# Convolution and spatial mixing block followed by a routed expert layer

A Trainium2 kernel in raw Bass, and a series of changes to it. Each change is traced through the code, then its result is given.

The kernel gives each engine one instruction stream and orders the streams only by counted semaphores. The sync engine loads weight tiles into two `raw` slots, the scalar engine rounds them, the pool engine subtracts the rounded part to leave the remainder, and the tensor engine projects with the high and low parts, while the vector engine does gating, normalisation and routing. Regions of on-chip memory are reused: `tails`, for instance, lies in region `Q_LO`, and five transfers from it raise `tails_out` before the vector engine goes on. Tokens are then sorted into expert slots of 128 rows, gathered from `h_rows`, run through 16 experts in one pass or five, and stored to `y_rows`. A closing loop over five token blocks gathers two expert rows per token, normalises them in two `fin` slots and writes the outputs.

## The inputs

The reference program's inputs, by name, type and shape:

~~~text
x_prompt: float32 [1, 512, 1024]
x_sample: float32 [8, 1, 1024]
state_conv_a: float32 [1, 8, 2, 1024]
state_conv_b: float32 [1, 8, 30, 1024]
w_in: float32 [1, 1024, 10240]
conv_a_w: float32 [1, 3, 1024]
w_a_out: float32 [1, 1024, 1024]
conv_b_w: float32 [1, 31, 1024]
conv_b_bias: float32 [1, 1024]
norm_b_g: float32 [1, 1024]
norm_b_b: float32 [1, 1024]
w_b_out: float32 [1, 1024, 1024]
v_norm_g: float32 [1, 1024]
v_norm_b: float32 [1, 1024]
w_spatial: float32 [1, 8, 128, 128]
b_spatial: float32 [1, 8, 128]
w_c_out: float32 [1, 1024, 1024]
w_o: float32 [1, 1024, 1024]
ln1_g: float32 [1, 1024]
ln1_b: float32 [1, 1024]
router_w: float32 [1024, 16]
router_b: float32 [16]
expert_w_gate: float32 [1, 16, 1024, 512]
expert_w_up: float32 [1, 16, 1024, 512]
expert_w_down: float32 [1, 16, 512, 1024]
ln2_g: float32 [1, 1024]
ln2_b: float32 [1, 1024]
~~~

## The kernel

This version passes the check below. Parts that the changes do not touch are left out, as marked.

~~~python
from contextlib import ExitStack
import concourse.bass as bass
from concourse import mybir
F32 = mybir.dt.float32
F32R = mybir.dt.float32r
BF16 = mybir.dt.bfloat16
I32 = mybir.dt.int32
ALU = mybir.AluOpType
ACT = mybir.ActivationFunctionType
AX = mybir.AxisListType
P = 128
D = 1024
KB = D // P
TP, TS = 512, 8
T = TP + TS
HALF = T // 2
NTB = 5
KA, KC = 3, 31
E, EF = 16, 512
FB = EF // P
GROUPS, PER_GROUP = 4, 4
PASSES = 5
ALPHA = 2.0 ** 0.25
EPS = 1e-5
A_BG, A_CG, A_H, B_VAL, B_GATE, C_U, C_V, G_A, G_B, G_C = (D * i for i in range(10))
R_CONVB, R_CONVA, R_BIAS, R_NBG, R_NBB, R_VG, R_VB, R_L1G, R_L1B, R_STA = 0, 31, 34, 35, 36, 37, 38, 39, 40, 41
NROWS = R_STA + 2 * TS
N_S1 = 0
N_GA = N_S1 + 6 * KB
N_U = N_GA + 2 * KB
N_GC = N_U + KB
N_GB = N_GC + 2 * KB
N_WO = N_GB + 2 * KB
N_END = N_WO + KB
ROUNDS = [("rows", 1), ("xs", 0), ("sb0", 1), ("sb1", 0), ("ws0", 1), ("ws1", 0),
# ... lines 36 to 40 left out
DONE = {name: i + 1 for i, (name, _) in enumerate(ROUNDS)}
TILE = dict(ROUNDS)
BEFORE = {name: next((n for n, t in reversed(ROUNDS[:i]) if t == tile), None) for i, (name, tile) in enumerate(ROUNDS)}
class Tally:
    def __init__(self, eng, sem, start=0):
        self.eng, self.sem, self.base, self.n, self.var = eng, sem, start, 0, None
    def inc(self, ins):
        ins.then_inc(self.sem, 1)
        self.n += 1
    def value(self, lag=0):
        now = self.base + self.n - lag
        return now if self.var is None else self.var + now
    def wait(self, lag=0):
        self.eng.wait_ge(self.sem, self.value(lag))
    def enter(self, i, per):
        self.outer, self.per, self.var, self.n0 = self.n, per, i * per, self.n
    def leave(self, count):
        assert self.n - self.n0 == self.per, (self.n - self.n0, self.per)
        self.var, self.n = None, self.n0 + self.per * count
def rep(ap, axis, n):
    v = ap.unsqueeze(axis)
    shape = list(v.shape)
    shape[axis] = n
    return v.to_broadcast(shape)
def build(nc, x_prompt, x_sample, state_conv_a, state_conv_b, w_in, conv_a_w, w_a_out, conv_b_w, conv_b_bias,
# ... lines 66 to 68 left out
    h_rows = nc.dram_tensor("h_rows", (T, D), F32, kind="Internal").ap()
    y_rows = nc.dram_tensor("y_rows", (PASSES * E * P, D), F32, kind="Internal").ap()
# ... lines 71 to 78 left out
    with ExitStack() as ctx:
        U = KB * T * 4
# ... lines 81 to 83 left out
        def region(name, size):
            at[name] = cursor[0]
            cursor[0] += (size + 31) // 32 * 32
# ... lines 87 to 89 left out
        def place(name, where, shape, dt=F32, plus=0):
            return nc.alloc_sbuf_tensor_at(name, shape, dt, offset=at[where] + plus)
        def sb(name, shape, dt=F32):
            size = 1
            for n in shape[1:]:
                size *= n
            region(name, size * (2 if dt == BF16 else 4))
            return place(name, name, shape, dt)
        def sem(name):
            return ctx.enter_context(nc.semaphore(name))
# ... lines 100 to 108 left out
        sq_h = place("sq_h", "V", [P, KB, T])
        tails = place("tails", "Q_LO", [38, 3, D])
        raw = place("raw", "RING", [P, 2, KB, P])
        w_hi = place("w_hi", "RING", [P, 2, KB, P], F32R, plus=2 * D * 4)
# ... lines 113 to 117 left out
        ws_nat = place("ws_nat", "CB", [P, KB, P])
        sb_t = place("sb_t", "Q_LO", [P, KB, TS, KC - 1])
        w_gate = [place("w_gate0", "P_HI", [P, KB, EF]), place("w_gate1", "Q_HI", [P, KB, EF])]
        w_up = [place("w_up0", "P_HI", [P, KB, EF], plus=16384), place("w_up1", "Q_HI", [P, KB, EF], plus=16384)]
# ... lines 122 to 127 left out
        y_out = place("y_out", "RING", [P, 2, D])
        ln2_rows = place("ln2_rows", "RING", [P, 2, D], plus=2 * D * 4)
        onehot = place("onehot", "RING", [P, 2, NTB, P], BF16, plus=4 * D * 4)
        y_a = place("y_a", "P_HI", [P, 2, D])
        y_b = place("y_b", "P_HI", [P, 2, D], plus=2 * D * 4)
        fin = place("fin", "P_HI", [P, 2, D], plus=4 * D * 4)
        ev = [sb(f"ev{i}", [P, T]) for i in range(5)]
        b_pad = sb("b_pad", [P, KC - 1 + T])
        a_pad = sb("a_pad", [P, KA - 1 + T])
        acc_b = sb("acc_b", [P, TP])
        acc_a = sb("acc_a", [P, T])
# ... lines 139 to 160 left out
        s_max, s_sum, s_w1, s_w2, s_ps, s_t, s_slot = (sb(f"s{i}", [P, NTB]) for i in range(7))
        slot_a, slot_b = sb("slot_a", [P, NTB], I32), sb("slot_b", [P, NTB], I32)
        ids = sb("ids", [P, E], I32)
        count_i = sb("count_i", [P, 1], I32)
# ... lines 165 to 168 left out
        pr = [ctx.enter_context(nc.psum_tensor(f"pr{i}", [P, 2, 512], F32)) for i in range(2)]
        work = [ctx.enter_context(nc.psum_tensor(f"work{i}", [P, 2, 512], F32)) for i in range(2)]
        x_in, rows_in, states_in, spatial_in, late_in = (sem(n) for n in ("x_in", "rows_in", "states_in", "spatial_in", "late_in"))
        const_ready, spatial_masked, pool_chain = sem("const_ready"), sem("spatial_masked"), sem("pool_chain")
        x_turned, x_rounded, x_split = sem("x_turned"), sem("x_rounded"), sem("x_split")
        raw_in = [sem("raw_in0"), sem("raw_in1")]
# ... lines 175 to 186 left out
        v_ready = sem("v_ready")
        tails_ready = sem("tails_ready")
        tails_out = sem("tails_out")
        vt_ready = sem("vt_ready")
        tail_cols = sem("tail_cols")
# ... lines 192 to 203 left out
        states_out = sem("states_out")
        slots_ready = sem("slots_ready")
        loads_begun, gathers_begun = sem("loads_begun"), sem("gathers_begun")
        more_posm = sem("more_posm")
        y_in = [sem("y_in0"), sem("y_in1")]
        y_read = sem("y_read")
        var_ready, std2_ready, scale_ready, normed, fin_ready, fin_g = (sem(n) for n in ("var_ready", "std2_ready", "scale_ready", "normed", "fin_ready", "fin_g"))
        fin_out = [sem("fin_out0"), sem("fin_out1")]
        class Pass:
            def __init__(self, tag):
                self.onehot_ready, self.ids_mm, self.ids_ready = sem(tag + "onehot"), sem(tag + "ids_mm"), sem(tag + "ids_ready")
                self.gathered = [sem(tag + "gathered0"), sem(tag + "gathered1")]
                self.turned, self.hs_t_ready = sem(tag + "turned"), sem(tag + "hs_t")
                self.gate_in = [sem(tag + "gate_in0"), sem(tag + "gate_in1")]
                self.up_in = [sem(tag + "up_in0"), sem(tag + "up_in1")]
                self.down_in = [sem(tag + "down_in0"), sem(tag + "down_in1")]
                self.gate_done, self.up_done, self.down_done = sem(tag + "gate_done"), sem(tag + "up_done"), sem(tag + "down_done")
                self.silu_ready, self.u_ready, self.y_ready = sem(tag + "silu"), sem(tag + "u"), sem(tag + "y_ready")
                self.stored = [sem(tag + "stored0"), sem(tag + "stored1")]
        first, further = Pass("first_"), Pass("more_")
        block = ctx.enter_context(nc.Block())
        READ = {"rows": (setup_done, 1), "xs": (x_split, KB + 1), "sb0": (setup_done, 2), "sb1": (setup_done, 3),
                "ws0": (setup_done, 4), "ws1": (setup_done, 5), "meanV": (centred, 1), "varV": (std_ready, 1),
                "meanB": (centred, 2), "varB": (std_ready, 2), "meanH": (centred, 3), "varH": (std_ready, 3),
                "tailB": (tails_ready, 1), "tailA": (tails_ready, 2), "tailV": (tails_ready, 3), "logits": (logits_ready, 1)}
        READ.update({f"vt{c}": (vt_ready, c + 1) for c in range(4)})
        READ.update({f"sp{q}": (spatial_read, q + 1) for q in range(4)})
        READ.update({f"ht{b}": (h_tok_ready, b + 1) for b in range(NTB)})
        def work_wait(eng, name):
            if BEFORE[name]:
                eng.wait_ge(*READ[BEFORE[name]])
        def further_passes(eng):
            eng.wait_ge(count_ready, 1)
            return eng.value_load(count_i[0:1, 0:1], min_val=0, max_val=T)
        @block.sync
        def _(sp):
            sp.dma_start(x_tok[:], x_prompt[0].rearrange("(b p) n -> p b n", p=P)).then_inc(x_in, 16)
            sp.dma_start(xs_tok[:], x_sample[:, 0, :]).then_inc(x_in, 16)
            def load(slot, n, view, col):
                sp.wait_ge(w_split, n + 1)
                sp.sem_inc(loads_begun, 1)
                sp.dma_start(raw[:, slot], view[:, :, bass.ds(col, P)]).then_inc(raw_in[slot], 16)
            with sp.Fori(0, KB) as j:
                for r, role in enumerate((B_GATE, B_VAL, C_V, A_CG, A_H, A_BG)):
                    load(r % 2, j * 6 + (N_S1 + r), in_v, j * P + role)
            def pairs(n0, gate, out_v):
                with sp.Fori(0, KB) as o:
                    load(0, o * 2 + n0, in_v, o * P + gate)
                    load(1, o * 2 + (n0 + 1), out_v, o * P)
            def singles(n0, view, col0):
                with sp.Fori(0, KB // 2) as i:
                    for s in range(2):
                        load(s, i * 2 + (n0 + s), view, i * 2 * P + (col0 + s * P))
            pairs(N_GA, G_A, a_out_v)
            singles(N_U, in_v, C_U)
            sp.dma_start(new_a_sample[0, :, 0:KA - 2, :], state_conv_a[0, :, 1:KA - 1, :]).then_inc(states_out, 16)
            sp.dma_start(new_b_sample[0, :, 0:KC - 2, :], state_conv_b[0, :, 1:KC - 1, :]).then_inc(states_out, 16)
            pairs(N_GC, G_C, c_out_v)
            pairs(N_GB, G_B, b_out_v)
            singles(N_WO, o_v, 0)
            def expert_load(ps, s, e, which):
                dst, src, k, sems = {"gate": (w_gate, gate_v, KB, ps.gate_in), "up": (w_up, up_v, KB, ps.up_in),
                                     "down": (w_down, down_v, FB, ps.down_in)}[which]
                sp.dma_start(dst[s][:], src[:, bass.ds(e * k, k), :]).then_inc(sems[s], 16)
            def expert_pass(ps, row0, n0, ready):
                for s in range(2):
                    if s < len(ready):
                        ready[s]()
                    for which in ("gate", "up", "down"):
                        expert_load(ps, s, s, which)
                if ready:
                    ready[2]()
                def store(s, e, t):
                    sp.wait_ge(ps.y_ready, t + 2)
                    sp.dma_start(y_rows[bass.ds(e * P + row0, P), :], y_out[:, s]).then_inc(ps.stored[s], 16)
                with sp.Fori(0, E // 2 - 1) as i:
                    for s in range(2):
                        e = i * 2 + s
                        t = e + n0
                        for which, done in (("gate", ps.gate_done), ("up", ps.up_done), ("down", ps.down_done)):
# ... lines 284 to 288 left out
            def slot0_free():
                sp.wait_ge(proj_done, 2 + N_WO + 1)
            def slot1_free():
                sp.wait_ge(h_pre, KB)
                sp.wait_ge(proj_done, 2 + N_END)
            def h_out():
                for b in range(NTB):
                    n = P if b < 4 else TS
                    sp.wait_ge(h_tok_ready, b + 1)
                    sp.dma_start(h_rows[b * P:b * P + n, :], h_tok[0:n, b, :]).then_inc(h_stored, 16)
# ... lines 299 to 304 left out
            with sp.If(n_max > P):
# ... lines 306 to 309 left out
                for s in range(2):
                    sp.wait_ge(further.stored[s], 16 * (E // 2 * (PASSES - 1) + 1))
                sp.nop()
            with sp.Else():
                sp.nop()
            sp.sem_inc(y_read, 1)
            for b in range(NTB):
                n = P if b < 4 else TS
                sp.wait_ge(fin_ready, b + 1)
                dst = y_prompt[0, b * P:(b + 1) * P, :] if b < 4 else y_sample[:, 0, :]
                sp.dma_start(dst, fin[0:n, b % 2, :]).then_inc(fin_out[b % 2], 16)
            sp.wait_ge(fin_out[0], 48)
            sp.wait_ge(fin_out[1], 32)
            sp.wait_ge(tails_out, 80)
            sp.wait_ge(states_out, 32)
        @block.gpsimd
        def _(pool):
# ... lines 327 to 330 left out
            pool.affine_select(out=ident[:], in_=ident[:], compare_op=ALU.not_equal, fill=1.0, base=0,
                               pattern=[[-1, P]], channel_multiplier=1).then_inc(const_ready, 1)
            pool.memset(mean_w[:], 1.0 / D)
            pool.memset(eps_t[:], EPS).then_inc(const_ready, 1)
            pool.wait_ge(spatial_in, 48)
            pool.affine_select(out=ws_nat[:], in_=ws_nat[:], compare_op=ALU.is_ge, fill=0.0, base=0,
                               pattern=[[0, KB], [-1, P]], channel_multiplier=1).then_inc(spatial_masked, 1)
            def lower(slot, n):
                pool.wait_ge(w_rounded, n + 1)
                pool.tensor_tensor(w_lo[:, slot], raw[:, slot], w_hi[:, slot].bitcast(F32), ALU.subtract).then_inc(w_split, 1)
            with pool.Fori(0, N_GA // 6) as j:
                for r in range(6):
# ... lines 343 to 345 left out
            chain.wait()
            pool.affine_select(out=tri[:], in_=tri[:], compare_op=ALU.is_ge, fill=0.0, base=-1,
                               pattern=[[1, P]], channel_multiplier=-1)
            pool.iota(id_cols[:, :, 0], pattern=[[P, NTB]], base=0, channel_multiplier=0, allow_small_or_imprecise_dtypes=True)
            pool.iota(id_cols[:, :, 1], pattern=[[0, NTB]], base=0, channel_multiplier=1, allow_small_or_imprecise_dtypes=True)
            pool.iota(e_off[:], pattern=[[0, NTB], [P, E]], base=0, channel_multiplier=0, allow_small_or_imprecise_dtypes=True)
            pool.iota(c4[:].rearrange("p b (g i) -> p (b g) i", i=PER_GROUP), pattern=[[0, NTB * GROUPS], [-1, PER_GROUP]],
                      base=PER_GROUP, channel_multiplier=0, allow_small_or_imprecise_dtypes=True).then_inc(const_ready, 1)
            with pool.Fori(0, (N_END - N_GA) // 2) as j:
                for s in range(2):
                    lower(s, j * 2 + (N_GA + s))
            pool.wait_ge(h_pre, KB)
            pool.iota(iota, pattern=[[1, P]], base=0, channel_multiplier=0,
                      allow_small_or_imprecise_dtypes=True).then_inc(const_ready, 1)
            def gathers(ps, n0):
                for e in range(E):
                    t = e + n0
                    pool.wait_ge(ps.ids_ready, t + 3)
                    pool.wait_ge(ps.turned, t + 1)
                    pool.sem_inc(gathers_begun, 1)
                    pool.indirect_dma_start(out=hs[:, e % 2, :], out_offset=None, in_=h_rows,
                                            in_offset=bass.IndirectOffsetOnAxis(ap=ids[:, e:e + 1], axis=0)).then_inc(ps.gathered[e % 2], 16)
            pool.wait_ge(h_stored, 16 * NTB)
            gathers(first, 0)
            def finish(table):
                pool.wait_ge(y_read, 1)
                pool.wait_ge(slots_ready, 2)
                def fetch(b):
                    n = P if b < 4 else TS
                    for dst, slot in ((y_a, slot_a), (y_b, slot_b)):
                        pool.indirect_dma_start(out=dst[0:n, b % 2, :], out_offset=None, in_=table,
                                                in_offset=bass.IndirectOffsetOnAxis(ap=slot[0:n, b:b + 1], axis=0)).then_inc(y_in[b % 2], 16)
                fetch(0)
                fetch(1)
                for b in range(NTB):
                    n = P if b < 4 else TS
                    pool.wait_ge(normed, b + 1)
                    pool.tensor_tensor(fin[0:n, b % 2, :], fin[0:n, b % 2, :], ln2_rows[0:n, 0, :], ALU.mult).then_inc(fin_g, 1)
                    if b + 2 < NTB:
                        fetch(b + 2)
            n_max = further_passes(pool)
            with pool.If(n_max > P):
                pool.wait_ge(first.turned, 2 + E)
                with pool.Fori(0, PASSES - 1) as q:
                    gathers(further, q * E)
                finish(y_rows)
            with pool.Else():
                finish(y_rows[0:E * P, :])
        @block.scalar
        def _(act):
            act.sem_inc(evacuated, 2)
            for view, r, k in ((conv_b_w[0], R_CONVB, KC), (conv_a_w[0], R_CONVA, KA), (conv_b_bias, R_BIAS, 1), (norm_b_g, R_NBG, 1),
                               (norm_b_b, R_NBB, 1), (v_norm_g, R_VG, 1), (v_norm_b, R_VB, 1), (ln1_g, R_L1G, 1), (ln1_b, R_L1B, 1),
                               (state_conv_a[0].rearrange("s k n -> (s k) n"), R_STA, 2 * TS)):
                act.dma_start(rows[r:r + k, :], view).then_inc(rows_in, 16)
            act.dma_start(sb_tok[:], state_conv_b[0].rearrange("(b s) k n -> (s k) b n", b=2)).then_inc(states_in, 16)
            act.dma_start(ws_nat[:], w_spatial[0].rearrange("g t s -> t g s")).then_inc(spatial_in, 16)
            act.dma_start(bs[:], b_spatial[0].partition_broadcast(P)).then_inc(spatial_in, 16)
            with nc.allow_non_contiguous_dma(reason="one weight per group"):
                act.dma_start(w00[:].unsqueeze(2), w_spatial[0, :, 0, 0:1].partition_broadcast(P)).then_inc(spatial_in, 16)
            act.dma_start(rw[:], router_w.rearrange("(k p) e -> p k e", p=P)).then_inc(late_in, 16)
            act.dma_start(rb[:], router_b.partition_broadcast(P)).then_inc(late_in, 16)
            def round_w(slot, use, n):
                act.wait_ge(raw_in[slot], use * 16 + 16)
                act.wait_ge(proj_done, n + 1)
                act.activation(w_hi[:, slot], raw[:, slot], ACT.Copy).then_inc(w_rounded, 1)
            def evacuate(n, src, out, func=ACT.Copy):
                act.wait_ge(proj_done, n + 3)
                act.activation(out, src[:, :, 0:HALF], func).then_inc(evacuated, 1)
            def halves(ap):
                return ap.rearrange("p (h t) -> p h t", h=2)
            for j in range(KB):
                act.wait_ge(x_turned, j + 1)
# ... lines 419 to 423 left out
            def next_w(s, use, n):
                round_w(1 - s, use if s == 0 else use + 1, n + 1)
            with act.Fori(0, KB) as j:
                for r, (out, func, g) in enumerate(((halves(ev[0][:]), ACT.Sigmoid, 1), (halves(ev[1][:]), ACT.Copy, 1),
                                                    (None, ACT.Copy, 0), (halves(ev[2][:]), ACT.Copy, 2),
                                                    (halves(ev[3][:]), ACT.Copy, 2), (halves(ev[4][:]), ACT.Copy, 3))):
                    n = j * 6 + r
                    next_w(r % 2, j * 3 + r // 2, n)
                    if out is None:
                        out = v[:, bass.ds(j, 1), :].rearrange("p o (h t) -> p (o h) t", h=2)
                    else:
                        act.wait_ge(gated, j * 3 + g)
                    evacuate(n, pr[r % 2], out, func)
            def gate_pairs(n0, m0, count, with_b=False):
                with act.Fori(0, count // 2) as i:
                    for b in range(2):
                        mm = i * 2 + (m0 + b)
                        for s in range(2):
                            n = i * 4 + (n0 + 2 * b + s)
                            next_w(s, i * 2 + (n0 // 2 + b), n)
                            if s == 0:
                                act.wait_ge(gated, mm + 26)
                            evacuate(n, pr[s], halves(ev[2 * b + s][:]), ACT.Copy if s else ACT.Sigmoid)
                        if with_b:
                            act.wait_ge(b_normed, i * 2 + (b + 1))
                            act.activation(sig_b[:, bass.ds(i * 2 + b, 1), :], cb[:, bass.ds(i * 2 + b, 1), :], ACT.Sigmoid).then_inc(b_sig, 1)
            def singles(n0, m0, count, last=False):
                with act.Fori(0, count // 2 - (1 if last else 0)) as i:
                    for s in range(2):
                        n = i * 2 + (n0 + s)
                        next_w(s, i + n0 // 2, n)
                        act.wait_ge(gated, i * 2 + (m0 + s + 26))
                        evacuate(n, pr[s], halves(ev[2 * s][:]))
                if last:
                    for s in range(2):
                        n = n0 + count - 2 + s
                        if s == 0:
                            next_w(s, n // 2, n)
                        act.wait_ge(gated, m0 + count - 2 + s + 26)
                        evacuate(n, pr[s], halves(ev[2 * s][:]))
            def root(name, k):
                act.wait_ge(round_done, DONE[name])
                if k:
                    act.wait_ge(std_used, k)
                act.activation(halves(std[:]), work[TILE[name]][:, :, 0:HALF], ACT.Sqrt, bias=eps_t[:]).then_inc(std_ready, 1)
# ... lines 469 to 475 left out
            for i, (name, k) in enumerate((("tailB", 38), ("tailA", 10), ("tailV", 8))):
                act.wait_ge(round_done, DONE[name])
                act.activation(tails[0:k, i, :].rearrange("p (h t) -> p h t", h=2), work[TILE[name]][0:k], ACT.Copy).then_inc(tails_ready, 1)
            act.wait_ge(tails_ready, 3)
            act.dma_start(new_b_prompt[0, 0], tails[0:30, 0, :]).then_inc(tails_out, 16)
            act.dma_start(new_b_sample[0, :, KC - 2, :], tails[30:38, 0, :]).then_inc(tails_out, 16)
            act.dma_start(new_a_prompt[0, 0], tails[0:2, 1, :]).then_inc(tails_out, 16)
            act.dma_start(new_a_sample[0, :, KA - 2, :], tails[2:10, 1, :]).then_inc(tails_out, 16)
            act.dma_start(new_v_sample[0, :, 0, :], tails[0:8, 2, :]).then_inc(tails_out, 16)
            singles(N_U, 8, 8)
            gate_pairs(N_GC, 16, 8, with_b=True)
# ... lines 487 to 491 left out
            for b in range(NTB):
                n = P if b < 4 else TS
                act.wait_ge(round_done, DONE[f"ht{b}"])
                act.activation(h_tok[0:n, b, :].rearrange("p (h t) -> p h t", h=2), work[TILE[f"ht{b}"]][0:n], ACT.Copy).then_inc(h_tok_ready, 1)
            act.wait_ge(proj_done, 2 + N_END)
            act.dma_start(ln2_rows[:, 0, :], ln2_g[0].partition_broadcast(P)).then_inc(late_in, 16)
            act.dma_start(ln2_rows[:, 1, :], ln2_b[0].partition_broadcast(P)).then_inc(late_in, 16)
            def turn_in(ps, s, t):
                act.wait_ge(ps.turned, t + 3)
                act.activation(hs_t[:, s].rearrange("p (h k) t -> p h (k t)", h=2), work[0][:], ACT.Copy).then_inc(ps.hs_t_ready, 1)
            def expert(ps, s, t, i, ahead):
                act.wait_ge(ps.gate_done, t + 1)
                act.activation(silu[:, s], pr[s][:, 0, :].rearrange("p (f t) -> p f t", f=FB), ACT.Silu).then_inc(ps.silu_ready, 1)
                if ahead:
                    turn_in(ps, 1 - s, t + 1)
                act.wait_ge(ps.down_done, t + 1)
                act.wait_ge(ps.stored[s], i * 16 + 16)
                act.activation(y_out[:, s].rearrange("p (h n) -> p h n", h=2), work[1][:], ACT.Copy).then_inc(ps.y_ready, 1)
            def expert_pass(ps, n0, i0):
                turn_in(ps, 0, n0)
                with act.Fori(0, E // 2 - 1) as i:
                    for s in range(2):
                        expert(ps, s, i * 2 + s + n0, i + i0, True)
                for s in range(2):
                    expert(ps, s, n0 + (E - 2 + s), i0 + (E // 2 - 1), s == 0)
            act.sem_inc(first.hs_t_ready, 1)
            act.sem_inc(first.y_ready, 1)
            act.wait_ge(mb_ready, 1)
            expert_pass(first, 0, 0)
            n_max = further_passes(act)
            with act.If(n_max > P):
                act.sem_inc(further.hs_t_ready, 1)
                act.sem_inc(further.y_ready, 1)
                with act.Fori(0, PASSES - 1) as q:
                    expert_pass(further, q * E, q * (E // 2))
                act.nop()
            with act.Else():
                act.nop()
            for b in range(NTB):
                n = P if b < 4 else TS
                s = b % 2
                act.wait_ge(var_ready, b + 1)
                act.activation(agg[0:n, s, 2:3], agg[0:n, s, 1:2], ACT.Sqrt, bias=eps_t[0:n]).then_inc(std2_ready, 1)
                act.wait_ge(scale_ready, b + 1)
                if b >= 2:
                    act.wait_ge(fin_out[s], 16 * (b // 2))
                act.activation(fin[0:n, s, :], y_a[0:n, s, :], ACT.Identity, scale=agg[0:n, s, 2:3],
                               bias=agg[0:n, s, 3:4]).then_inc(normed, 1)
        @block.tensor
        def _(pe):
            pe.sem_inc(proj_done, 2)
            pe.wait_ge(const_ready, 1)
            pe.wait_ge(x_in, 32)
            for j in range(KB):
                if j >= 4:
                    pe.wait_ge(x_split, j - 3)
                for b in range(4):
                    mm = pe.transpose(pr[j // 2 % 2][:, j % 2, b * P:(b + 1) * P], x_tok[:, b, j * P:(j + 1) * P], ident[:])
                mm.then_inc(x_turned, 1)
            pe.wait_ge(rows_in, 160)
            for k in range(KB):
                mm = pe.transpose(work[1][:, 0, k * NROWS:(k + 1) * NROWS], rows[:, k * P:(k + 1) * P], ident[0:NROWS, 0:NROWS])
            mm.then_inc(round_done, 1)
            for k in range(KB):
                mm = pe.transpose(work[0][:, 0, k * TS:(k + 1) * TS], xs_tok[:, k * P:(k + 1) * P], ident[0:TS, 0:TS])
            mm.then_inc(round_done, 1)
            pe.wait_ge(states_in, 16)
            for i in range(2):
                work_wait(pe, f"sb{i}")
                for k in range(4 * i, 4 * i + 4):
# ... lines 562 to 572 left out
            pe.wait_ge(x_split, KB + 1)
            def project(slot, n, hi, lo):
                pe.wait_ge(w_split, n + 3)
                pe.wait_ge(evacuated, n + 1)
                for k in range(KB):
                    for w, x in ((w_hi, hi), (w_hi, lo), (w_lo, hi)):
                        for h in range(2):
                            mm = pe.matmul(pr[slot][:, h, 0:HALF], w[:, slot, k, :], x[:, k, h * HALF:(h + 1) * HALF],
                                           start=(k == 0 and w is w_hi and x is hi), stop=(k == KB - 1 and w is w_lo))
                mm.then_inc(proj_done, 1)
            def mean(name, z):
                work_wait(pe, name)
                for h in range(2):
                    for k in range(KB):
                        mm = pe.matmul(work[TILE[name]][:, h, 0:HALF], mean_w[:], z[:, k, h * HALF:(h + 1) * HALF],
                                       start=(k == 0), stop=(k == KB - 1))
                mm.then_inc(round_done, 1)
# ... lines 590 to 592 left out
            def pairs(n0, count, hi, lo, ready):
                with pe.Fori(0, count) as o:
                    project(0, o * 2 + n0, x_hi, x_lo)
                    pe.wait_ge(ready, KB)
                    project(1, o * 2 + (n0 + 1), hi, lo)
            def singles(n0, hi, lo):
                with pe.Fori(0, KB // 2) as i:
                    for s in range(2):
                        project(s, i * 2 + (n0 + s), hi, lo)
            pe.wait_ge(const_ready, 2)
            pe.wait_ge(evacuated, N_GA + 2)
            mean("meanV", v)
# ... lines 605 to 645 left out
            for b in range(NTB):
                n = P if b < 4 else TS
                for k in range(KB):
                    mm = pe.matmul(work[1][0:n, 0, b * E:(b + 1) * E], m[:, k, b * P:b * P + n], rw[:, k, :],
                                   start=(k == 0), stop=(k == KB - 1))
            mm.then_inc(round_done, 1)
            for b in range(NTB):
                n = P if b < 4 else TS
                work_wait(pe, f"ht{b}")
                for k in range(KB):
                    mm = pe.transpose(work[TILE[f"ht{b}"]][0:n, k // 4, k % 4 * P:(k % 4 + 1) * P], m[:, k, b * P:b * P + n], ident[:])
                mm.then_inc(round_done, 1)
            pe.wait_ge(mb_ready, 1)
            pe.wait_ge(const_ready, 3)
            work_wait(pe, "pos")
            for b in range(NTB):
# ... lines 662 to 667 left out
            def find_ids(ps, n0):
                with pe.Fori(0, E // 2) as i:
                    pe.wait_ge(ps.y_ready, n0 + 1)
                    for s in range(2):
                        pe.wait_ge(ps.onehot_ready, i * 2 + s + n0 + 1)
                        pe.wait_ge(ps.ids_ready, i * 2 + s + n0 + 1)
                        for b in range(NTB):
                            mm = pe.matmul(work[1][:, s, 0:2], onehot[:, s, b, :], id_cols[:, b, :], start=(b == 0), stop=(b == NTB - 1))
                        mm.then_inc(ps.ids_mm, 1)
            def turn(ps, s, t, use):
                pe.wait_ge(ps.gathered[s], use * 16 + 16)
                pe.wait_ge(ps.hs_t_ready, t + 1)
                for k in range(KB):
                    mm = pe.transpose(work[0][:, k // 4, k % 4 * P:(k % 4 + 1) * P], hs[:, s, k * P:(k + 1) * P], ident[:])
                mm.then_inc(ps.turned, 1)
# ... lines 683 to 701 left out
            def expert_pass(ps, n0, i0):
                find_ids(ps, n0)
                turn(ps, 0, n0, i0)
                with pe.Fori(0, E // 2 - 1) as i:
                    for s in range(2):
                        expert(ps, s, i * 2 + s + n0, i + i0, True)
                for s in range(2):
                    expert(ps, s, n0 + (E - 2 + s), i0 + (E // 2 - 1), s == 0)
# ... lines 710 to 721 left out
        def _(dve):
            chain = Tally(dve, dve_chain)
            last = [chain]
            def do(ins, tally=chain):
                tally.inc(ins)
                last[0] = tally
            def settle():
                last[0].wait()
# ... lines 730 to 733 left out
            def to(s):
                return tallies[s]
            to_logits, to_mb, to_count, to_slots = (Tally(dve, s) for s in (logits_ready, mb_ready, count_ready, slots_ready))
            to_var, to_scale, to_fin = (Tally(dve, s) for s in (var_ready, scale_ready, fin_ready))
            def col(k, r):
                return par[:, bass.ds(k * NROWS + r, 1)]
            def blk(t, k, a=0, b=T):
                return t[:, bass.ds(k, 1), a:b].rearrange("p o t -> p (o t)")
# ... lines 742 to 812 left out
            def centre(name, z):
                dve.wait_ge(round_done, DONE[name])
                for h in range(2):
                    part = z[:, :, h * HALF:(h + 1) * HALF]
                    do(dve.tensor_tensor(part, part, rep(work[TILE[name]][:, h, 0:HALF], 1, KB), ALU.subtract),
                       to(centred) if h else chain)
            def squares(z, out):
                settle()
                do(dve.tensor_tensor(out[:], z[:], z[:], ALU.mult), to(sq_ready))
            def whiten(z, k):
                dve.wait_ge(std_ready, k)
                settle()
                do(dve.reciprocal(std[:], std[:]))
                settle()
                do(dve.tensor_tensor(z[:], z[:], rep(std[:], 1, KB), ALU.mult), to(std_used))
                settle()
            def affine(z, k, g, b, tally):
                do(dve.tensor_scalar(z[:, k, :], z[:, k, :], col(k, g), col(k, b), ALU.mult, ALU.add), tally)
            def merge(n0, o, b, how):
                dve.wait_ge(evacuated, o * 2 + (n0 + 1 + 3))
                gate, prod = ev[2 * b], ev[2 * b + 1]
                if how == "first":
                    do(dve.tensor_tensor(blk(m, o), gate[:], prod[:], ALU.mult), gates)
                    return
                do(dve.tensor_tensor(gate[:], gate[:], prod[:], ALU.mult))
                settle()
                do(dve.tensor_tensor(blk(m, o), blk(m, o), gate[:], ALU.add), gates)
                if how == "last":
                    settle()
                    split(blk(m, o), blk(q_hi, o), blk(q_lo, o), to(merged_split))
            def split(z, hi, lo, tally):
                do(dve.tensor_copy(hi, z))
                settle()
                do(dve.tensor_tensor(lo, z, hi.bitcast(F32), ALU.subtract), tally)
# ... lines 847 to 869 left out
            do(dve.tensor_tensor(v[:, :, TP:T], v[:, :, TP:T], bs[:, :, 0:1].to_broadcast([P, KB, TS]), ALU.add))
            dve.wait_ge(tails_out, 80)
            for i in range(KB):
                dve.wait_ge(evacuated, N_U + i + 3)
# ... lines 874 to 916 left out
            def step(ins, tally=chain):
                do(ins, tally)
                settle()
# ... lines 920 to 930 left out
            def first_of(values, top, is_first, best, n):
                step(dve.tensor_reduce(top, values, AX.X, ALU.max))
                step(dve.tensor_tensor(is_first, values, rep(top, 2, n), ALU.is_equal))
                step(dve.tensor_tensor(is_first, is_first, grp(c4)[:, 0:is_first.shape[1], :], ALU.mult))
                step(dve.tensor_reduce(best, is_first, AX.X, ALU.max))
                step(dve.tensor_tensor(is_first, is_first, rep(best, 2, n), ALU.is_equal))
            dve.wait_ge(const_ready, 3)
            first_of(grp(probs), flat(g_m1), grp(oh1), flat(g_t), PER_GROUP)
            step(dve.scalar_tensor_tensor(probs[:], oh1[:], -2.0, probs[:], ALU.mult, ALU.add))
# ... lines 940 to 957 left out
            do(dve.tensor_copy(pos[:], work[1][:, 0, 0:NTB * E].rearrange("p (b e) -> p b e", e=E)))
            step(dve.tensor_reduce(s_ps[:, 0:1], work[1][:, 0, NTB * E:(NTB + 1) * E], AX.X, ALU.max))
            do(dve.tensor_copy(count_i[:], s_ps[:, 0:1]), to_count)
            step(dve.tensor_tensor(posm[:], pos[:], mb[:], ALU.mult))
            step(dve.scalar_tensor_tensor(posm[:], mb[:], -1.0, posm[:], ALU.add, ALU.add))
            def find_ids(ps, n0, hot, cast):
                for e in range(0, E, 2):
                    for s in range(2):
                        do(dve.tensor_tensor(onehot[:, s], rep(iota, 1, NTB), rep(posm[:, :, e + s], 2, P), ALU.is_equal), hot)
                    for s in range(2):
                        dve.wait_ge(ps.ids_mm, n0 + (e + s + 1))
                        with nc.allow_low_precision(reason="whole numbers"):
                            do(dve.tensor_reduce(ids[:, e + s:e + s + 1], work[1][:, s, 0:2], AX.X, ALU.add), cast)
            def experts(ps, n0, tally):
                def one(s, t):
                    dve.wait_ge(ps.silu_ready, t + 1)
                    dve.wait_ge(ps.up_done, t + 1)
                    do(dve.tensor_tensor(u_t[:, s].rearrange("p f t -> p (f t)"), silu[:, s].rearrange("p f t -> p (f t)"),
                                         pr[s][:, 1, :], ALU.mult), tally)
                with dve.Fori(0, E // 2) as i:
                    for s in range(2):
                        one(s, i * 2 + s + n0)
            hot, cast, us = Tally(dve, first.onehot_ready), Tally(dve, first.ids_ready, 2), Tally(dve, first.u_ready)
            dve.sem_inc(first.ids_ready, 2)
            dve.wait_ge(const_ready, 4)
            find_ids(first, 0, hot, cast)
            last[0] = cast
            for oh, out in ((oh1, slot_a), (oh2, slot_b)):
                do(dve.tensor_tensor(t2[:], oh[:], e_off[:], ALU.mult))
                do(dve.tensor_tensor(probs[:], oh[:], pos[:], ALU.mult))
                settle()
                do(dve.tensor_reduce(s_slot[:], t2[:], AX.X, ALU.add))
                step(dve.tensor_reduce(s_ps[:], probs[:], AX.X, ALU.add))
                step(dve.tensor_tensor(s_slot[:], s_slot[:], s_ps[:], ALU.add))
                for k in range(1, PASSES):
                    step(dve.tensor_scalar(s_t[:], s_ps[:], float(k * P), float(E * P - P), ALU.is_ge, ALU.mult))
                    step(dve.tensor_tensor(s_slot[:], s_slot[:], s_t[:], ALU.add))
                step(dve.tensor_copy(out[:], s_slot[:]), to_slots)
            experts(first, 0, us)
            n_max = further_passes(dve)
            with dve.If(n_max > P):
                dve.sem_inc(further.ids_ready, 2)
                dve.wait_ge(first.y_ready, E + 1)
                hot, cast, us = Tally(dve, further.onehot_ready), Tally(dve, further.ids_ready, 2), Tally(dve, further.u_ready)
                more = Tally(dve, more_posm)
                with dve.Fori(0, PASSES - 1) as q:
                    for t, n in ((hot, E), (cast, E), (more, 1)):
                        t.enter(q, n)
                    do(dve.tensor_scalar(posm[:], posm[:], -float(P), None, ALU.add), more)
                    settle()
                    find_ids(further, q * E, hot, cast)
# ... lines 1009 to 1011 left out
                    experts(further, q * E, us)
                dve.nop()
            with dve.Else():
                dve.nop()
            dve.wait_ge(late_in, 64)
            def combine(b):
                n, s = P if b < 4 else TS, b % 2
                dve.wait_ge(y_in[s], 32 * (b // 2) + 32)
                a = y_a[0:n, s, :]
                step(dve.tensor_scalar(a, a, s_w1[0:n, b:b + 1], None, ALU.mult))
                step(dve.scalar_tensor_tensor(a, y_b[0:n, s, :], s_w2[0:n, b:b + 1], a, ALU.mult, ALU.add))
                step(dve.scalar_tensor_tensor(a, h_tok[0:n, b, :], ALPHA, a, ALU.mult, ALU.add))
                for h in range(2):
                    do(dve.bn_stats(stats[0:n, s, h, :], y_a[0:n, s, h * 512:(h + 1) * 512]))
                settle()
                step(dve.bn_aggr(agg[0:n, s, 0:2], stats[0:n, s].rearrange("p h c -> p (h c)")), to_var)
# ... lines 1028 to 1030 left out
            def shift(b):
                n, s = P if b < 4 else TS, b % 2
                dve.wait_ge(fin_g, b + 1)
                do(dve.tensor_tensor(fin[0:n, s, :], fin[0:n, s, :], ln2_rows[0:n, 1, :], ALU.add), to_fin)
            last[0] = chain
            combine(0)
# ... lines 1037 to 1040 left out
_INS = ['x_prompt', 'x_sample', 'state_conv_a', 'state_conv_b', 'w_in', 'conv_a_w', 'w_a_out', 'conv_b_w', 'conv_b_bias',
        'norm_b_g', 'norm_b_b', 'w_b_out', 'v_norm_g', 'v_norm_b', 'w_spatial', 'b_spatial', 'w_c_out', 'w_o', 'ln1_g', 'ln1_b',
        'router_w', 'router_b', 'expert_w_gate', 'expert_w_up', 'expert_w_down', 'ln2_g', 'ln2_b']
_OUTS = [(1, 512, 1024), (8, 1, 1024), (1, 1, 2, 1024), (1, 1, 30, 1024), (1, 8, 2, 1024), (1, 8, 30, 1024), (1, 8, 1, 1024)]
def kernel(**inputs):
# ... lines 1046 to 1051 left out
    for name in _INS:
        a = _np.ascontiguousarray(inputs[name])
        arrays[f"in_{name}_dram"] = a
        args.append(nc.dram_tensor(f"in_{name}_dram", a.shape, _mybir.dt.from_np(a.dtype), kind="ExternalInput").ap())
    for i, shape in enumerate(_OUTS):
        args.append(nc.dram_tensor(f"out_{i}_dram", shape, _mybir.dt.float32, kind="ExternalOutput").ap())
# ... lines 1058 to 1061 left out
~~~

## The check

Each version is built for the chip and then run in the instruction-level simulator with its race detector on. The run must end, and the outputs must be finite and agree with the reference within bounds. A version can fail by a data race (a PSUM bank conflict among them), a semaphore race, a deadlock, NaN or inf, wrong values, a read of memory that it has not written, or a refusal by the build. The simulator fills memory that was never written with NaN and refuses most reads of bytes that still belong to an earlier tile.

## Change 1, to the kernel above

~~~diff
--- before.py
+++ after.py
@@ -367,30 +367,29 @@
                                             in_offset=bass.IndirectOffsetOnAxis(ap=ids[:, e:e + 1], axis=0)).then_inc(ps.gathered[e % 2], 16)
             pool.wait_ge(h_stored, 16 * NTB)
             gathers(first, 0)
-            def finish(table):
-                pool.wait_ge(y_read, 1)
-                pool.wait_ge(slots_ready, 2)
-                def fetch(b):
-                    n = P if b < 4 else TS
-                    for dst, slot in ((y_a, slot_a), (y_b, slot_b)):
-                        pool.indirect_dma_start(out=dst[0:n, b % 2, :], out_offset=None, in_=table,
-                                                in_offset=bass.IndirectOffsetOnAxis(ap=slot[0:n, b:b + 1], axis=0)).then_inc(y_in[b % 2], 16)
-                fetch(0)
-                fetch(1)
-                for b in range(NTB):
-                    n = P if b < 4 else TS
-                    pool.wait_ge(normed, b + 1)
-                    pool.tensor_tensor(fin[0:n, b % 2, :], fin[0:n, b % 2, :], ln2_rows[0:n, 0, :], ALU.mult).then_inc(fin_g, 1)
-                    if b + 2 < NTB:
-                        fetch(b + 2)
             n_max = further_passes(pool)
             with pool.If(n_max > P):
                 pool.wait_ge(first.turned, 2 + E)
                 with pool.Fori(0, PASSES - 1) as q:
                     gathers(further, q * E)
-                finish(y_rows)
+                pool.nop()
             with pool.Else():
-                finish(y_rows[0:E * P, :])
+                pool.nop()
+            pool.wait_ge(y_read, 1)
+            pool.wait_ge(slots_ready, 2)
+            def fetch(b):
+                n = P if b < 4 else TS
+                for dst, slot in ((y_a, slot_a), (y_b, slot_b)):
+                    pool.indirect_dma_start(out=dst[0:n, b % 2, :], out_offset=None, in_=y_rows,
+                                            in_offset=bass.IndirectOffsetOnAxis(ap=slot[0:n, b:b + 1], axis=0)).then_inc(y_in[b % 2], 16)
+            fetch(0)
+            fetch(1)
+            for b in range(NTB):
+                n = P if b < 4 else TS
+                pool.wait_ge(normed, b + 1)
+                pool.tensor_tensor(fin[0:n, b % 2, :], fin[0:n, b % 2, :], ln2_rows[0:n, 0, :], ALU.mult).then_inc(fin_g, 1)
+                if b + 2 < NTB:
+                    fetch(b + 2)
         @block.scalar
         def _(act):
             act.sem_inc(evacuated, 2)
@@ -533,8 +532,6 @@
                 act.wait_ge(var_ready, b + 1)
                 act.activation(agg[0:n, s, 2:3], agg[0:n, s, 1:2], ACT.Sqrt, bias=eps_t[0:n]).then_inc(std2_ready, 1)
                 act.wait_ge(scale_ready, b + 1)
-                if b >= 2:
-                    act.wait_ge(fin_out[s], 16 * (b // 2))
                 act.activation(fin[0:n, s, :], y_a[0:n, s, :], ACT.Identity, scale=agg[0:n, s, 2:3],
                                bias=agg[0:n, s, 3:4]).then_inc(normed, 1)
         @block.tensor
~~~

The change moves the body of `finish` behind the branch on `n_max`, fetching always from the whole of `y_rows`, and removes the scalar engine's wait on `fin_out`. Two things are to be checked: whether every `y_rows` row named by `slot_a` and `slot_b` is stored before `fetch` in either branch, and whether each `fin` slot has been read by its outgoing transfer before the scalar engine rewrites it.

A token at `pos` of expert e gets row 128e + `pos`, plus 16 × 128 − 128 = 1920 for each k from 1 to 4 with `pos` ≥ 128k. With `n_max` at most 128 every row lies in the first 2048, those of the first pass. Otherwise the sync engine waits for both `further.stored` counts before it raises `y_read`. The moved body keeps `pool.wait_ge(y_read, 1)` and `pool.wait_ge(slots_ready, 2)` ahead of `fetch(0)`, so the same rows are read behind the same waits.

Block b uses `fin` slot `b % 2`. Block 0 leaves slot 0 by a sync transfer issued after `fin_ready` at 1, and the end of that transfer shows in `fin_out[0]` at 16. Block 2 is written to slot 0 by the scalar engine after `var_ready` and `scale_ready` at 3, both raised by the vector engine. `combine(2)` in turn waits for `y_in[0]` at 64, raised by gathers. The only printed waits left on `fin_out` are the sync engine's closing 48 and 32. The activation for block 2 can thus overwrite the 128 rows that the transfer of block 0 is still reading.

Verdict: it fails with a data race.

Result: the version failed with a data race.

~~~text
RaceCondition: Single-core race (core 0)
WRITE(fin_88) without proper synchronization with prior op READ(fin_88) that updates fin_out0 to 16, but this WRITE only waited on fin_out0 >= 0. The prior op is SDMA packets on HWDGE queue of SP (qSPDynamicHW) engines 0,1,2,3,4,5,6,7,8,9,10,11,12,13,14,15 (#185 on engine 0).
Prior Instruction I-591 :  SP DMACopy wait:S[fin_ready]>=1 out=[dt.float32@out_0_dram_set:[[1024, 128], [1, 1024]]] in=[dt.float32@fin_88_set:[[2048, 128], [1, 1024]]] queue=qSPDynamicHW mode=Copy oob_is_err=True cce_op=AluOpType.bypass single_packet=False ant_dge_precooked=True  update:S[fin_out0]+=16
[cut]
~~~

## Change 2, to the kernel above

~~~diff
--- before.py
+++ after.py
@@ -256,6 +256,12 @@
                         load(s, i * 2 + (n0 + s), view, i * 2 * P + (col0 + s * P))
             pairs(N_GA, G_A, a_out_v)
             singles(N_U, in_v, C_U)
+            sp.wait_ge(tails_ready, 3)
+            sp.dma_start(new_b_prompt[0, 0], tails[0:30, 0, :]).then_inc(tails_out, 16)
+            sp.dma_start(new_b_sample[0, :, KC - 2, :], tails[30:38, 0, :]).then_inc(tails_out, 16)
+            sp.dma_start(new_a_prompt[0, 0], tails[0:2, 1, :]).then_inc(tails_out, 16)
+            sp.dma_start(new_a_sample[0, :, KA - 2, :], tails[2:10, 1, :]).then_inc(tails_out, 16)
+            sp.dma_start(new_v_sample[0, :, 0, :], tails[0:8, 2, :]).then_inc(tails_out, 16)
             sp.dma_start(new_a_sample[0, :, 0:KA - 2, :], state_conv_a[0, :, 1:KA - 1, :]).then_inc(states_out, 16)
             sp.dma_start(new_b_sample[0, :, 0:KC - 2, :], state_conv_b[0, :, 1:KC - 1, :]).then_inc(states_out, 16)
             pairs(N_GC, G_C, c_out_v)
@@ -367,30 +373,29 @@
                                             in_offset=bass.IndirectOffsetOnAxis(ap=ids[:, e:e + 1], axis=0)).then_inc(ps.gathered[e % 2], 16)
             pool.wait_ge(h_stored, 16 * NTB)
             gathers(first, 0)
-            def finish(table):
-                pool.wait_ge(y_read, 1)
-                pool.wait_ge(slots_ready, 2)
-                def fetch(b):
-                    n = P if b < 4 else TS
-                    for dst, slot in ((y_a, slot_a), (y_b, slot_b)):
-                        pool.indirect_dma_start(out=dst[0:n, b % 2, :], out_offset=None, in_=table,
-                                                in_offset=bass.IndirectOffsetOnAxis(ap=slot[0:n, b:b + 1], axis=0)).then_inc(y_in[b % 2], 16)
-                fetch(0)
-                fetch(1)
-                for b in range(NTB):
-                    n = P if b < 4 else TS
-                    pool.wait_ge(normed, b + 1)
-                    pool.tensor_tensor(fin[0:n, b % 2, :], fin[0:n, b % 2, :], ln2_rows[0:n, 0, :], ALU.mult).then_inc(fin_g, 1)
-                    if b + 2 < NTB:
-                        fetch(b + 2)
             n_max = further_passes(pool)
             with pool.If(n_max > P):
                 pool.wait_ge(first.turned, 2 + E)
                 with pool.Fori(0, PASSES - 1) as q:
                     gathers(further, q * E)
-                finish(y_rows)
+                pool.nop()
             with pool.Else():
-                finish(y_rows[0:E * P, :])
+                pool.nop()
+            pool.wait_ge(y_read, 1)
+            pool.wait_ge(slots_ready, 2)
+            def fetch(b):
+                n = P if b < 4 else TS
+                for dst, slot in ((y_a, slot_a), (y_b, slot_b)):
+                    pool.indirect_dma_start(out=dst[0:n, b % 2, :], out_offset=None, in_=y_rows,
+                                            in_offset=bass.IndirectOffsetOnAxis(ap=slot[0:n, b:b + 1], axis=0)).then_inc(y_in[b % 2], 16)
+            fetch(0)
+            fetch(1)
+            for b in range(NTB):
+                n = P if b < 4 else TS
+                pool.wait_ge(normed, b + 1)
+                pool.tensor_tensor(fin[0:n, b % 2, :], fin[0:n, b % 2, :], ln2_rows[0:n, 0, :], ALU.mult).then_inc(fin_g, 1)
+                if b + 2 < NTB:
+                    fetch(b + 2)
         @block.scalar
         def _(act):
             act.sem_inc(evacuated, 2)
@@ -533,8 +538,6 @@
                 act.wait_ge(var_ready, b + 1)
                 act.activation(agg[0:n, s, 2:3], agg[0:n, s, 1:2], ACT.Sqrt, bias=eps_t[0:n]).then_inc(std2_ready, 1)
                 act.wait_ge(scale_ready, b + 1)
-                if b >= 2:
-                    act.wait_ge(fin_out[s], 16 * (b // 2))
                 act.activation(fin[0:n, s, :], y_a[0:n, s, :], ACT.Identity, scale=agg[0:n, s, 2:3],
                                bias=agg[0:n, s, 3:4]).then_inc(normed, 1)
         @block.tensor
@@ -979,7 +982,6 @@
                         one(s, i * 2 + s + n0)
             hot, cast, us = Tally(dve, first.onehot_ready), Tally(dve, first.ids_ready, 2), Tally(dve, first.u_ready)
             dve.sem_inc(first.ids_ready, 2)
-            dve.wait_ge(const_ready, 4)
             find_ids(first, 0, hot, cast)
             last[0] = cast
             for oh, out in ((oh1, slot_a), (oh2, slot_b)):
~~~

The change adds five `tails` transfers on the sync engine beside the scalar engine's, moves the body of `finish` behind the branch, and removes the scalar engine's waits on `fin_out` and the vector engine's wait on `const_ready` at 4. Two things are to be checked: whether `iota` is written before `find_ids` on the vector engine reads it, and whether each `fin` slot's outgoing transfer has ended before the scalar engine rewrites it.

The `iota` write carries the fourth increment of `const_ready`, behind `pool.wait_ge(h_pre, KB)`. The vector engine's remaining wait asks for 3, which the iota into `c4` completes. The first `onehot` comparison has no order after `iota`, a fault.

Block 2 rewrites `fin` slot 0 after `var_ready` and `scale_ready` at 3, while the end of block 0's transfer shows in `fin_out[0]`, which the scalar engine no longer waits for. That is a further fault. Both come late: the `iota` follows the lowering of weights up to number 111, and the sync engine loads numbers 72 to 111 behind its five new transfers; `fin` follows the expert passes.

Those five transfers break first. They read `tails`, in `Q_LO`, after `tails_ready` at 3. Ten transfers now bring `tails_out` to 160, but `dve.wait_ge(tails_out, 80)` opens on the scalar engine's five. `split` may then write `q_lo`, whose blocks 0 and 1, 2080 bytes each, cover the 4096 bytes of `tails[0:30, 0, :]`. No wait holds that write back until the sync engine's transfer has read.

Verdict: it fails with a data race.

Result: the version failed with a data race.

~~~text
RaceCondition: Single-core race (core 0)
READ(tails_62) without proper synchronization with prior op WRITE(q_lo_52) which is DVE instruction #417, but this READ is only synchronized with DVE instructions through #414. The current op is SDMA packets on HWDGE queue of SP (qSPDynamicHW) engines 0,1,2,3,4,5,6,7,8,9,10,11,12,13,14 (#74 on engine 0).
Prior Instruction I-4567 : DVE TensorTensor wait:S[dve_chain]>=331 out=[dt.float32r@q_lo_52_set+520:[[4160, 128], [1, 520]]] in=[dt.float32@v_56_set+520:[[4160, 128], [1, 520]], dt.float32@q_hi_51_set+520:[[4160, 128], [1, 520]]] op=AluOpType.subtract  update:S[c_split]++1
[cut]
~~~

## Change 3, to the kernel above

~~~diff
--- before.py
+++ after.py
@@ -979,7 +979,6 @@
                         one(s, i * 2 + s + n0)
             hot, cast, us = Tally(dve, first.onehot_ready), Tally(dve, first.ids_ready, 2), Tally(dve, first.u_ready)
             dve.sem_inc(first.ids_ready, 2)
-            dve.wait_ge(const_ready, 4)
             find_ids(first, 0, hot, cast)
             last[0] = cast
             for oh, out in ((oh1, slot_a), (oh2, slot_b)):
~~~

The change removes the vector engine's wait for `const_ready` to reach 4 before its first call of `find_ids`. Two things are to be checked: whether the calls of `find_ids` for `further` read `iota` only after it is written, and whether the waits left ahead of the first `onehot` comparison order it after the `iota` that the pool engine writes behind `h_pre`.

The calls for `further` stand behind `dve.wait_ge(first.y_ready, E + 1)`. The scalar engine adds 1 at the start and 1 per expert, so 17 needs all 16 experts, and each `turn` waits for a gather that the pool engine issues behind its `iota`. Those calls wait for no increment of the `iota` itself; they only follow those gathers. The first call cannot: `pool.wait_ge(ps.ids_ready, t + 3)` holds gather 0 until that call has produced an id.

The printed increments of `const_ready` come from the pool engine: `ident` makes 1, `eps_t` 2, the iota into `c4` 3 and `iota` itself 4. Between the last two the pool engine lowers 112 − 48 = 64 weights and waits for `h_pre` at 8. The vector engine's remaining wait is `dve.wait_ge(const_ready, 3)`. The Trainium skill, in "GPSIMD Engine Reference", says that completion gates only what waits on the instruction's semaphore. `h_pre` releases the pool engine and signals nothing back. The first comparison of `rep(iota, 1, NTB)` with `posm` therefore reads `iota` with no order after its write.

Verdict: it fails with a data race.

Result: the version failed with a data race.

~~~text
RaceCondition: Single-core race (core 0)
READ(ev0_89) without proper synchronization with prior op WRITE(ev0_89) which is Pool instruction #138, but this READ is only synchronized with Pool instructions through #137.
Prior Instruction I-675 :  PL Iota wait:S[h_pre]>=8 out=[dt.float32@ev0_89_set:[[520, 128], [1, 128]]] pattern=[[1, 128]] base=0 channel_multiplier=0  update:S[const_ready]++1
Current Instruction I-4944 : DVE TensorTensor out=[dt.bfloat16@onehot_85_set:[[1280, 128], [1, 640]]] in=[dt.float32@ev0_89_set:[[520, 128], [0, 5], [1, 128]], dt.float32@router5_121_set:[[80, 128], [16, 5], [0, 128]]] op=AluOpType.is_equal  update:S[first_onehot]++1
~~~

## Change 4, to the kernel above

~~~diff
--- before.py
+++ after.py
@@ -367,30 +367,29 @@
                                             in_offset=bass.IndirectOffsetOnAxis(ap=ids[:, e:e + 1], axis=0)).then_inc(ps.gathered[e % 2], 16)
             pool.wait_ge(h_stored, 16 * NTB)
             gathers(first, 0)
-            def finish(table):
-                pool.wait_ge(y_read, 1)
-                pool.wait_ge(slots_ready, 2)
-                def fetch(b):
-                    n = P if b < 4 else TS
-                    for dst, slot in ((y_a, slot_a), (y_b, slot_b)):
-                        pool.indirect_dma_start(out=dst[0:n, b % 2, :], out_offset=None, in_=table,
-                                                in_offset=bass.IndirectOffsetOnAxis(ap=slot[0:n, b:b + 1], axis=0)).then_inc(y_in[b % 2], 16)
-                fetch(0)
-                fetch(1)
-                for b in range(NTB):
-                    n = P if b < 4 else TS
-                    pool.wait_ge(normed, b + 1)
-                    pool.tensor_tensor(fin[0:n, b % 2, :], fin[0:n, b % 2, :], ln2_rows[0:n, 0, :], ALU.mult).then_inc(fin_g, 1)
-                    if b + 2 < NTB:
-                        fetch(b + 2)
             n_max = further_passes(pool)
             with pool.If(n_max > P):
                 pool.wait_ge(first.turned, 2 + E)
                 with pool.Fori(0, PASSES - 1) as q:
                     gathers(further, q * E)
-                finish(y_rows)
+                pool.nop()
             with pool.Else():
-                finish(y_rows[0:E * P, :])
+                pool.nop()
+            pool.wait_ge(y_read, 1)
+            pool.wait_ge(slots_ready, 2)
+            def fetch(b):
+                n = P if b < 4 else TS
+                for dst, slot in ((y_a, slot_a), (y_b, slot_b)):
+                    pool.indirect_dma_start(out=dst[0:n, b % 2, :], out_offset=None, in_=y_rows,
+                                            in_offset=bass.IndirectOffsetOnAxis(ap=slot[0:n, b:b + 1], axis=0)).then_inc(y_in[b % 2], 16)
+            fetch(0)
+            fetch(1)
+            for b in range(NTB):
+                n = P if b < 4 else TS
+                pool.wait_ge(normed, b + 1)
+                pool.tensor_tensor(fin[0:n, b % 2, :], fin[0:n, b % 2, :], ln2_rows[0:n, 0, :], ALU.mult).then_inc(fin_g, 1)
+                if b + 2 < NTB:
+                    fetch(b + 2)
         @block.scalar
         def _(act):
             act.sem_inc(evacuated, 2)
~~~

The change moves the body of `finish` out of both arms of the pool engine's branch on `n_max` to a single copy behind it, which fetches from the whole of `y_rows`. Two things are to be checked: whether `slot_a` and `slot_b` name only `y_rows` rows that the arm taken has stored, and whether `y_read` at 1 orders `fetch` after those stores in both arms.

`s_slot` is 128e + `pos`, and the loop over k from 1 to 4 adds 16 × 128 − 128 = 1920 wherever `pos` ≥ 128k. `count_i` is the largest of the expert counts, and the branches on `n_max` test it. In the `Else` arm it is at most 128, so positions stay below 128, no term is added, and the rows lie in 0 to 2047, exactly `y_rows[0:E * P, :]`. Naming the whole table there reads no other row. In the other arm, 520 tokens give positions up to 519, hence k up to 4 and rows below 5 × 2048 = 10240, the five passes' rows.

`sp.sem_inc(y_read, 1)` stands behind both arms of the sync engine's branch. The larger arm first waits for `further.stored[s]` at 16 × (8 × 4 + 1) = 528, which is 32 stores per slot and a start of 16. No sync line changes, and each pool arm still meets `y_read` at 1 and `slots_ready` at 2 before `fetch(0)`. The body runs once either way, so the 32 per block on `y_in` and the five counts of `fin_g` stay as they were.

Verdict: it passes the check.

Result: the version passed the check.
